# A change to a kernel

A Trainium2 kernel in Tile. Each change is traced through the code before it is run; then its result is given, and at the end why.

## The inputs

From the reference program:

~~~python
D_MODEL = 1024
BATCH = 1
SEQ = 1024
DEPTH = 1
PLE_DIM = 256
HEAD_DIM = 64
RWKV_HEADS = 8
RWKV_DIM = RWKV_HEADS * HEAD_DIM
DECAY_LORA = 64
ICLR_LORA = 64
GATE_LORA = 128
GN_EPS = 64e-5
ATTN_GROUPS = ((128, 1), (512, 4), (2048, 16))
HEADS_PER_GROUP = 4
ATTN_HEADS = HEADS_PER_GROUP * len(ATTN_GROUPS)
ATTN_DIM = ATTN_HEADS * HEAD_DIM
ATTN_OUT_DIM = HEADS_PER_GROUP * HEAD_DIM
BAND_BLOCK = 128
ROPE_THETA = 10000.0
NEG_INF = -1e30
D_FF = 2816
RMS_EPS = 1e-6
N_BRANCHES = 2
RWKV_COLS = 3 * RWKV_DIM + DECAY_LORA + ICLR_LORA + GATE_LORA
ATTN_COLS = 3 * ATTN_DIM
GATE_COLS = N_BRANCHES * D_MODEL
IN_COLS = RWKV_COLS + ATTN_COLS + GATE_COLS
kernel_name = 'hybrid_rwkv7_dilated_attn_macaron_block'
_first_inputs = setup_inputs
_narrow_inputs = setup_inputs
~~~

The reference program's inputs, by name, type and shape:

~~~text
x: float32 [1, 1024, 1024]
p: float32 [1, 1, 1024, 256]
positions: int32 [1, 1024]
ffn1_norm: float32 [1, 1024]
ffn1_w_gate: float32 [1, 1024, 2816]
ffn1_w_up: float32 [1, 1024, 2816]
ffn1_w_down: float32 [1, 2816, 1024]
mix_norm: float32 [1, 1024]
w_in: float32 [1, 1024, 6144]
rwkv_mu: float32 [1, 1792]
rwkv_w0: float32 [1, 512]
rwkv_w2: float32 [1, 64, 512]
rwkv_a0: float32 [1, 512]
rwkv_a2: float32 [1, 64, 512]
rwkv_g2: float32 [1, 128, 512]
rwkv_k_k: float32 [1, 512]
rwkv_k_a: float32 [1, 512]
rwkv_r_k: float32 [1, 8, 64]
rwkv_gn_w: float32 [1, 512]
rwkv_gn_b: float32 [1, 512]
q_norm: float32 [1, 64]
k_norm: float32 [1, 64]
w_br_rwkv: float32 [1, 512, 1024]
w_br_attn: float32 [1, 256, 1024]
w_out: float32 [1, 1024, 1024]
ffn2_norm: float32 [1, 1024]
ffn2_w_gate: float32 [1, 1024, 2816]
ffn2_w_up: float32 [1, 1024, 2816]
ffn2_w_down: float32 [1, 2816, 1024]
ple_norm: float32 [1, 1024]
ple_w_gate: float32 [1, 1024, 1024]
ple_w_proj: float32 [1, 256, 1024]
~~~

## The kernel

This version passes the check below. Parts that the changes do not touch are left out, as marked.

~~~python
from contextlib import ExitStack
import numpy as np
import concourse.bass as bass
import concourse.tile as tile
from concourse import mybir
from concourse._compat import with_exitstack
F32 = mybir.dt.float32
F32R = mybir.dt.float32r
I32 = mybir.dt.int32
AF = mybir.ActivationFunctionType
ALU = mybir.AluOpType
AX = mybir.AxisListType
PSUM = bass.MemoryType.PSUM
DRAM = bass.MemoryType.DRAM
P = 128
# ... lines 16 to 18 left out
KB = 8
FF = 2816
NFB = FF // P
HALF = 512
# ... lines 23 to 84 left out
def weave(streams, until, burst=0.9):
# ... lines 86 to 92 left out
    while streams and not until():
# ... lines 94 to 97 left out
        dense = [e for e in ok if e[0] == "F"]
        small_ok = [e for e in ok if e[0] != "F"]
# ... lines 100 to 121 left out
        if r[0]:
            hist.append((now, now + r[0], 1.0 if pick[0] == "F" else r[3] if len(r) > 3 else 0.3))
# ... lines 124 to 126 left out
        if pick[0] == "F":
# ... lines 128 to 131 left out
class K:
    def __init__(self, ctx, tc, a):
# ... lines 134 to 136 left out
        self.wp = ctx.enter_context(self.pool("wp"))
        self.dp = ctx.enter_context(tc.tile_pool(name="dp", bufs=1, space=DRAM))
# ... lines 139 to 146 left out
    def t(self, pool, shape, tag, dt=F32, bufs=None):
        kw = {} if bufs is None else {"bufs": bufs}
        return pool.tile(shape, dt, tag=tag, name=self.nm(tag), **kw)
# ... lines 150 to 184 left out
    def split(self, dst, src, lo_eng=None, hi_scale=None):
        nc = self.nc
        nc.scalar.activation(dst[:, 0], src, AF.Copy)
        (lo_eng or nc.vector).tensor_tensor(out=dst[:, 1], in0=src, in1=dst[:, 0].bitcast(F32), op=ALU.subtract)
    def wchunk(self, src, kdim, pool=None, tag="wsp", bufs=3):
# ... lines 190 to 193 left out
        sp = self.t(pool or self.wp, [P, 2, 1024], tag, dt=F32R, bufs=bufs)
        self.split(sp[:, :, :n], st[:, :n], lo_eng=nc.gpsimd)
# ... lines 196 to 201 left out
    def norm_sq(self, x, i, sp, junk=None):
# ... lines 203 to 218 left out
    def form(self, F, n, q):
        if n in F:
            return F[n][q]
        hp, fb = F["pools"]
        pool, tag = {1: (fb, "f1%d"), 2: (hp, "h%d0"), 3: (hp, "h%d1"), 4: (hp, "h%d0"), 5: (hp, "h%d1"), 6: (fb, "f6%d"),
                     7: (fb, "f7%d")}[n]
        F[n] = [self.t(pool, [P, 2, HALF], tag % (b + (4 if n in (4, 5) else 0)), dt=F32R) for b in range(4)]
        return F[n][q]
    def f32_slot(self, F, tag, shape):
        return self.t(F["pools"][1], shape, tag)
    def xnorm(self, x, hf, ss, sp, out):
# ... lines 230 to 233 left out
        for i in range(4):
# ... lines 235 to 239 left out
            xn.append(xt)
# ... lines 241 to 247 left out
    def forms_0(self, F, xn, gcol, nq, pp):
        V, A = self.nc.vector, self.nc.scalar
        F["B21"] = [self.f32_slot(F, f"f6{2 + q2}", [P, 2, HALF]) for q2 in range(2)]
        for q in range(4):
# ... lines 252 to 254 left out
            f = self.form(F, 2, q)
# ... lines 256 to 258 left out
            b21 = F["B21"][q // 2][:, q % 2]
# ... lines 260 to 263 left out
            self.split(self.form(F, 4, q), t)
            yield
    def forms_1(self, F, xn, gcol, fw, sp, pp):
        V, A, G = self.nc.vector, self.nc.scalar, self.nc.gpsimd
        b12, b11, b22, b21 = [], [], [], F["B21"]
        for q2 in range(2):
            b11.append(self.t(sp, [P, 2, HALF], "act", bufs=3))
            for q in range(2):
                f = F[2][2 * q2 + q]
                G.tensor_tensor(out=b11[q2][:, q], in0=f[:, 0].bitcast(F32), in1=f[:, 1].bitcast(F32), op=ALU.add)
        for q in range(4):
            g1, g2 = self.col(gcol, q), self.col(gcol, 4 + q)
            if q % 2 == 0:
                b12.append(self.t(self.wp, [P, 1024], "wst", bufs=2).rearrange("p (q f) -> p q f", q=2))
                b22.append(self.f32_slot(F, f"f6{q // 2}", [P, 2, HALF]))
# ... lines 279 to 284 left out
        def put(n, op, l, r):
            nonlocal flip
            for q2 in range(2):
# ... lines 288 to 292 left out
                for q in range(2):
                    flip = not flip
                    self.split(self.form(F, n, 2 * q2 + q), t[:, q], lo_eng=V if flip else G)
# ... lines 296 to 305 left out
    def st_raw(self, w, p, wr):
        R = self.t(wr, [P, 4, HALF], "wr", bufs=2)
# ... lines 308 to 331 left out
    def st_pre_ops(self, Rs, nq):
        G = self.nc.gpsimd
        out = []
        for R, tag in zip(Rs, ("nta", "ntb")):
# ... lines 336 to 338 left out
            self.split(X[:, :, 0], R[:, 3], lo_eng=G)
            self.split(X[:, :, 1], t, lo_eng=G)
            out.append({4: (X, 0), 2: (X, 1)})
        return out
    def ffn_up(self, wg, wu, F, R0, ops0, wr, nq, fw, sp, pp, actD, wd, forms):
        nc = self.nc
        V, A, G = nc.vector, nc.scalar, nc.gpsimd
# ... lines 346 to 348 left out
        def state(w, acts):
            s = S()
            s.gate, s.act, s.done, s.first = w == 0, acts, {}, acts is None
            return s
        def use(s, f, ts, v, eng):
            a = s.act[f][:, ts]
            if s.gate:
# ... lines 356 to 362 left out
        def mul(s, n, op):
# ... lines 364 to 366 left out
            self.st_mm(ps, op[n], F[n], True, True)
            return ps
        def mul_new(n2):
            items = []
            for s, n, op in n2:
                s.done[n] = self.gbank() if n == 2 else bank(n)
                items.append((s.done[n], op[n], F[n]))
            self.st_mm_new(items)
        def temp(s, tag):
            if not s.gate:
# ... lines 377 to 386 left out
        def M1(s, op):
# ... lines 388 to 390 left out
            E = V if s.first else G
# ... lines 392 to 429 left out
        def both(n):
            X = self.st_slot()
            if n == 3:
                for c in range(2):
                    self.split(X[:, :, c], R0[c][:, 0], lo_eng=G)
            else:
# ... lines 436 to 438 left out
                self.split(X, t, lo_eng=G)
# ... lines 440 to 458 left out
        def raw(i):
            if i < len(ms):
                p, w = ms[i]
                R[2 * p + w] = self.st_raw((wg, wu)[w], p, wr)
        def x3(r):
            X = self.st_slot()
            self.split(X, r[:, 0:4:3], lo_eng=G)
            return {3: (X, 0), 4: (X, 1)}
        def x4(r):
# ... lines 468 to 470 left out
            self.split(X[:, :, 0], t, lo_eng=G)
            return {1: (X, 0)}
        def x1(r):
# ... lines 474 to 476 left out
            self.split(X, t, lo_eng=G)
            return {5: (X, 0), 2: (X, 1)}
        def x2(r):
# ... lines 480 to 482 left out
            self.split(X, t, lo_eng=G)
# ... lines 484 to 492 left out
        for i, (p, w) in enumerate(ms):
            nop = {}
            nr = R.get(2 * p + w + 1)
            def nxt(f):
                if nr is not None:
                    nop.update(f(nr))
                elif f in (x3, x1):
                    step = 0 if f is x3 else 1
                    last[2][step] = self.down_forms0(last, step, F["pools"][0], nq)
# ... lines 502 to 517 left out
            if i == len(ms) - 2:
                last = self.down_first(actD, wd, wr)
# ... lines 520 to 523 left out
    def down_first(self, actD, wd, wr):
        b, a = (self.t(wr, [P, 4, HALF], "wr", bufs=2) for _ in range(2))
# ... lines 526 to 528 left out
    def down_aform(self, hp, n=None):
        self.nform = self.nform + 1 if n is None else n
        return self.t(hp, [P, 2, HALF], f"h{self.nform % 8}0", dt=F32R)
    def down_forms_53(self, hp, s, a, b, fives):
        V = self.nc.vector
        W = self.st_slot()
        V.tensor_tensor(out=s, in0=a[0], in1=a[1], op=ALU.add)
        X5, X3 = self.down_aform(hp, fives), self.down_aform(hp)
        self.split(X5, s)
        self.split(X3, a[0])
        V.tensor_tensor(out=b[0], in0=b[0], in1=b[1], op=ALU.subtract)
        self.split(W, b[2], lo_eng=self.nc.gpsimd)
        return {5: (X5, W[:, :, 1]), 3: (X3, W[:, :, 0])}
    def down_forms0(self, first, p, hp, nq):
        b, a, _ = first
        return self.down_forms_53(hp, self.t(nq, [P, HALF], ("nta", "ntb")[p]), (a[:, 2 * p], a[:, 2 * p + 1]),
                                  (b[:, 2 * p], b[:, 2 * p + 1], b[:, 2 * p:2 * p + 2]), 4 if p == 0 else None)
    def ffn_down(self, x, load_x, actD, wd, wr, hp, sp, pp, gcol, first, hT, hook, preload):
        nc = self.nc
        V, A, G = nc.vector, nc.scalar, nc.gpsimd
# ... lines 549 to 553 left out
        def load_a(th, par, t):
            m = 2 if (th, par) == (1, 1) else 4
            n = min(m, NP - m * t)
            if m == 2:
                d = self.t(hp, [P, 2, HALF], f"h{t}1")
            else:
                d = self.t(sp, [P, 4, HALF], "a2" if th != par else "a1", bufs=3)
            o = 2 * m * t + par
            nc.sync.dma_start(d[:, :n], actD[o:o + 2 * n - 1:2, :, th * HALF:(th + 1) * HALF].rearrange("c p f -> p c f"))
            for q in range(n):
                aa[th, par, m * t + q] = d[:, q]
        def load_b(g, b):
            p0 = per[g] * b
            n = min(per[g], NP - p0)
            R = self.t(wr, [P, 4, HALF], "wr", bufs=2)
# ... lines 569 to 577 left out
            if g == 1:
                W = self.t(self.wp, [P, 1024], "wst", bufs=2).rearrange("p (q n) -> p q n", q=2)
# ... lines 580 to 599 left out
        def add(eng, out, l, r, op=ALU.add):
            eng.tensor_tensor(out=out, in0=l, in1=r, op=op)
        def forms(g, p):
            a11, a12, a21, a22 = (aa.get((th, par, p)) for th in range(2) for par in range(2))
            b = bb[p]
            ws = lambda: self.t(sp, [P, HALF], "ws", bufs=2)
            if g == 0:
                return self.down_forms_53(hp, ws(), (a11, a12), b, None)
            W = self.st_slot()
            if g == 1:
                s = ws()
                add(V, s, a11, a22)
                X1, X4 = self.down_aform(hp), self.down_aform(hp)
                self.split(X1, s)
                self.split(X4, a22)
                add(V, b[0], b[0], b[3], ALU.subtract)
                add(V, b[1], b[1], b[3])
                self.split(W, b[2], lo_eng=G)
# ... lines 618 to 629 left out
            self.split(W[:, :, 0], s)
            self.split(W[:, :, 1], t, lo_eng=G)
# ... lines 632 to 634 left out
        def drain(n, i, ps):
            for th, c, sg in dest[n]:
                xs = x[4 * th + i][:, c * HALF:(c + 1) * HALF]
# ... lines 638 to 656 left out
        for s, (g, p) in enumerate(steps):
# ... lines 658 to 673 left out
            if g == 3:
                if p == 0:
                    xt = [self.t(hp, [P, D], f"h{6 + q}1") for q in range(2)] + [self.t(sp, [P, D], f"x{q}n") for q in "ab"]
                    xn = self.xnorm(x, 0, self.ss, sp, lambda i: xt[i])
                elif 2 <= p < 10:
                    hT[p - 2][0] = self.half(hp, p - 2, 0)
# ... lines 680 to 684 left out
    def rwkv(self, hT, sp, pp, filler):
# ... lines 686 to 709 left out
        def zblock(blk, W, hf, dst):
            ps = self.gbank()
            for kb in range(KB):
                self.mm3(ps, (W[:, 0, kb], W[:, 1, kb]), self.hs(hT, kb, hf * HALF, HALF), kb == 0, kb == KB - 1)
                if kb < KB - 1:
# ... lines 715 to 729 left out
        def zw(blk):
            return self.wchunk(w_in[:, blk * P:(blk + 1) * P].rearrange("(k p) n -> p k n", p=P), KB)
# ... lines 732 to 737 left out
        for hf in range(2):
# ... lines 739 to 753 left out
        def zstage(u):
# ... lines 755 to 761 left out
            for x in (1, 0, 2):
                W = zw(4 * x + hb)
# ... lines 764 to 790 left out
        weave([["B", sb()], ["C", sc()], ["A", sa()], ["F", sz()]] + filler, lambda: ("c", len(units) - 1) in done, BURST)
        return yT
    def wkv_a(self, env, hb, hf, u):
        nc = self.nc
        V, A, G, PE = nc.vector, nc.scalar, nc.gpsimd, nc.tensor
        ident = self.ident
        sp, pp, c = env["sp"], env["pp"], env["c"]
        lora, wl, hw0, ka2, rki, smask = (env[n] for n in ("lora", "wl", "hw0", "ka2", "rki", "smask"))
        fs = slice(hb * P, (hb + 1) * P)
        hsl = slice(hf * HALF, (hf + 1) * HALF)
# ... lines 801 to 804 left out
        PE.matmul(ps, lhsT=wl[0:64, fs], rhs=lora[0:64, hsl], start=True, stop=True)
        PE.matmul(ps2, lhsT=wl[64:128, fs], rhs=lora[64:128, hsl], start=True, stop=True)
        sg = self.t(sp, [P, 8, 65], "sg")
        G.memset(sg[:, :, 0:1], 0.0)
# ... lines 809 to 831 left out
        G.tensor_tensor(out=k, in0=k, in1=f, op=ALU.mult)
# ... lines 833 to 846 left out
        G.tensor_tensor(out=QR[:, :, 2:4], in0=p2(r), in1=Pe2[:, :, :, 1:65], op=ALU.mult)
# ... lines 848 to 882 left out
        at = self.t(sp, [64, 16, 16], "at")
# ... lines 884 to 889 left out
        G.memset(XT, 0.0)
        G.memset(XT.rearrange("p a b -> p (a b)")[:, 0:256:17], 1.0)
# ... lines 892 to 911 left out
        G.tensor_tensor(out=rk, in0=r, in1=k, op=ALU.mult)
# ... lines 913 to 938 left out
        G.memset(TT, 0.0)
# ... lines 940 to 945 left out
    def wkv_b(self, env, hb, hf, u):
        nc = self.nc
        V, A, G, PE = nc.vector, nc.scalar, nc.gpsimd, nc.tensor
        ident = self.ident
        sp, pp = env["sp"], env["pp"]
# ... lines 951 to 954 left out
        hsl = slice(hf * HALF, (hf + 1) * HALF)
# ... lines 956 to 1020 left out
        G.memset(N1[:, :, 16:32], 0.0)
# ... lines 1022 to 1041 left out
        if hf == 0:
            G.memset(S[:, 0], 0.0)
# ... lines 1044 to 1076 left out
    def wkv_c(self, env, hb, hf, u):
        nc = self.nc
        V, A, G, PE = nc.vector, nc.scalar, nc.gpsimd, nc.tensor
        ident = self.ident
        sp, pp = env["sp"], env["pp"]
# ... lines 1082 to 1085 left out
        hsl = slice(hf * HALF, (hf + 1) * HALF)
        vr = (slice(0, 64), slice(64, 128))
        gs = self.t(sp, [P, HALF], "gsl", bufs=1)
        nc.sync.dma_start(gs.rearrange("p (i f) -> p i f", i=4), gD[hsl, fs].rearrange("(i p) f -> p i f", p=P))
# ... lines 1090 to 1112 left out
        G.tensor_tensor(out=i4(yc), in0=i4(yc), in1=gn[:, 0:1].to_broadcast([P, 4, P]), op=ALU.mult)
        G.tensor_tensor(out=i4(yc), in0=i4(yc), in1=gn[:, 1:2].to_broadcast([P, 4, P]), op=ALU.add)
        for e in range(2):
            G.tensor_tensor(out=hs_(sq)[vr[e]], in0=UV[vr[e], :, e].rearrange("p i (h s) -> p i h s", h=2),
                            in1=bc(bon)[vr[e]], op=ALU.mult)
        G.tensor_tensor(out=yc, in0=yc, in1=sq, op=ALU.add)
# ... lines 1119 to 1125 left out
        nc.sync.dma_start(yT[hb, :, hsl], yo)
        yield 0.43, 0
    def gate_w(self, b, *to):
        c0 = GATE0 + b * P
        return self.wchunk(self.a["w_in"][:, c0:c0 + P].rearrange("(k p) n -> p k n", p=P), KB, *to)
    def gate(self, hT, W, b, hf, gD, st, more):
        ps = self.gbank()
        for kb in range(KB):
            self.mm3(ps, (W[:, 0, kb], W[:, 1, kb]), self.hs(hT, kb, hf * HALF, HALF), kb == 0, kb == KB - 1)
            if kb < KB - 1:
# ... lines 1136 to 1139 left out
    def gates(self, hT, sp, gD, blocks):
        for b in blocks:
            W = self.gate_w(b)
            for hf in range(2):
                st = self.t(sp, [P, HALF], "gst2", bufs=2)
                yield from self.gate(hT, W, b, hf, gD, st, hf == 0)
    def rope(self, sp, ta, tb):
        nc, a = self.nc, self.a
        V, A = nc.vector, nc.scalar
# ... lines 1149 to 1199 left out
    def qkv_tile(self, hT, W, tok, dst, more):
        ps = self.gbank(256)
        for kb in range(KB):
# ... lines 1203 to 1205 left out
            self.mm3(ps, (t[:, 0, tk], t[:, 1, tk]), (w[:, 0, kb % 4], w[:, 1, kb % 4]), kb == 0, kb == KB - 1)
            if kb % 2 and kb < KB - 1:
# ... lines 1208 to 1210 left out
    def qkv_first(self, hT, sp, rawD):
        for x in range(3):
            W = self.qkv_weights(0, x)
# ... lines 1214 to 1218 left out
    def qkv_gemm(self, hT, sp, sp1, env, vD):
        done = env["done"]
        for g in range(1, NG):
            for x in range(2):
                yield lambda: g == 1 and x == 0 or ("post", g - 1 + x, 1 - x, 1) in done
                W = self.qkv_weights(g, x)
# ... lines 1225 to 1231 left out
            W = self.qkv_weights(g, 2)
            if g == 1:
                vt = env["v"][g] = self.t(sp1, [P, NT, 256], "vt", bufs=2)
# ... lines 1235 to 1243 left out
            if g == 2:
                yield lambda: ("core", 0) in done
                vt = env["v"][g] = self.t(sp1, [P, NT, 256], "vt", bufs=2)
# ... lines 1247 to 1250 left out
    def qk_post(self, sp, sp1, pp, rawD, env):
        nc = self.nc
        V, A, G, PE = nc.vector, nc.scalar, nc.gpsimd, nc.tensor
        done = env["done"]
        for g in range(NG):
            yield lambda: g < 2 or ("core", g - 2) in done
            tr = [self.t(sp, [P, 2, T], f"qkT{qk}", bufs=2) for qk in range(2)]
            for n in range(4):
                qk, hf = (n % 2, n // 2) if g == 0 else (n // 2, n % 2)
                Ct, St = self.rt[qk]
                if g == 0:
                    raw = self.t(sp1, [P, T], f"ot{n % 2}").rearrange("p (i h d) -> p i h d", i=4, h=4)
# ... lines 1263 to 1273 left out
                G.tensor_tensor(out=t1, in0=raw, in1=bc(Ct, 0, 64), op=ALU.mult)
# ... lines 1275 to 1304 left out
    def unperm(self, dst, src, g, b):
        A = self.nc.scalar
# ... lines 1307 to 1316 left out
    def attn_core(self, sp, sp1, pp, cm, oD, stD, env):
        nc = self.nc
        V, A, G, PE = nc.vector, nc.scalar, nc.gpsimd, nc.tensor
        done = env["done"]
        for g in range(NG):
# ... lines 1322 to 1352 left out
            for j in range(NT):
# ... lines 1354 to 1363 left out
                yield 0.86 * nk, 0
                if j + 1 < NT:
                    if j == 3:
                        yield lambda: have(1)
                    scores(j + 1)
                    yield 0.43 * nks[j + 1], 0.3
                yield lambda: g == 0 or ("v", g, j) in done
                vt = env["v"][g]
                if j % 4 == 0:
                    po = [self.t(pp, [P, 4, P], "po", bufs=2) for _ in range(2)]
                for pr in range(2):
                    for h in range(2):
                        for kt in range(nk):
                            PE.matmul(po[pr][64 * h:64 * h + 64, j % 4],
                                      lhsT=vt[:, k0 // P + kt, (2 * pr + h) * 64:(2 * pr + h) * 64 + 64],
                                      rhs=PT[:, kt, 2 * pr + h], start=(kt == 0), stop=(kt == nk - 1))
                if j == 3:
                    ot = [self.t(sp1, [P, T], f"ot{pr}") for pr in range(2)]
                if j % 4 == 3:
                    for pr in range(2):
                        self.unperm(ot[pr], po[pr].rearrange("p j f -> p (j f)"), g, j // 4)
                yield 0.43 * nk, 1.0
            for pr in range(2):
                nc.sync.dma_start(oD[g, pr], ot[pr])
            for w in range(2):
                row = self.t(sp, [P, 4, 2 * P], "S", bufs=2)[0:4].rearrange("p h f -> p (h f)")
                for b in range(2):
                    pt = self.t(pp, [P, 4, P], "pt", bufs=2)
                    for q in range(4):
                        PE.transpose(pt[0:4, q], st[:, w, 4 * b + q], self.ident)
                    self.unperm(row, pt[0:4].rearrange("p j f -> p (j f)"), g, b)
                nc.sync.dma_start(stD[2 * g + w], row)
                yield 1.7, 0
            done.add(("core", g))
    def attn_combine(self, sp, oD, stD, fD, dst, out):
        nc = self.nc
        V, A, G = nc.vector, nc.scalar, nc.gpsimd
        ml = self.t(sp, [32, 6, P], "ml")
        nc.sync.dma_start(ml, stD.rearrange("w h (j f) -> (h j) w f", f=P))
        os_ = {}
        def load_o(hf, pr):
            o = os_[hf, pr] = self.t(sp, [P, 3, HALF], "ob", bufs=2)
            nc.sync.dma_start(o, oD[:, pr, :, hf * HALF:(hf + 1) * HALF].rearrange("g p f -> p g f"))
        load_o(0, 0)
        load_o(0, 1)
        m = [ml[:, 2 * g] for g in range(3)]
        l = [ml[:, 2 * g + 1] for g in range(3)]
        M = self.t(sp, [32, P], "cM")
        V.tensor_tensor(out=M, in0=m[0], in1=m[1], op=ALU.max)
        V.tensor_tensor(out=M, in0=M, in1=m[2], op=ALU.max)
        e = self.t(sp, [32, 3, P], "ce")
        for g in range(3):
            V.tensor_tensor(out=e[:, g], in0=m[g], in1=M, op=ALU.subtract)
        A.activation(e, e, AF.Exp)
        den = self.t(sp, [32, 3, P], "cden")
        for g in range(3):
            V.tensor_tensor(out=den[:, g], in0=e[:, g], in1=l[g], op=ALU.mult)
        V.tensor_tensor(out=M, in0=den[:, 0], in1=den[:, 1], op=ALU.add)
        V.tensor_tensor(out=M, in0=M, in1=den[:, 2], op=ALU.add)
        V.reciprocal(M, M)
        V.tensor_tensor(out=e, in0=e, in1=M[:, None].to_broadcast([32, 3, P]), op=ALU.mult)
        nc.sync.dma_start(fD.rearrange("g h (j f) -> (h j) g f", f=P), e)
        yield 0, 10
        for hf in range(2):
            hsl = slice(hf * HALF, (hf + 1) * HALF)
            for pr in range(2):
                if hf:
                    load_o(hf, pr)
                fb = self.t(sp, [P, 3, HALF], "fb", bufs=2)
                for h in range(2):
                    nc.sync.dma_start(fb[64 * h:64 * h + 64], fD[:, 2 * pr + h, hsl].partition_broadcast(64))
                o = os_[hf, pr]
                V.tensor_tensor(out=o[:, 0:2], in0=o[:, 0:2], in1=fb[:, 0:2], op=ALU.mult)
                G.tensor_tensor(out=o[:, 2], in0=o[:, 2], in1=fb[:, 2], op=ALU.mult)
                V.tensor_tensor(out=o[:, 0], in0=o[:, 0], in1=o[:, 1], op=ALU.add)
                V.tensor_tensor(out=o[:, 0], in0=o[:, 0], in1=o[:, 2], op=ALU.add)
                self.split(dst[pr][:, :, hsl], o[:, 0])
                yield 0, 4
            out["ya", hf] = True
    def branch_r(self, h2, yT, gateD, mx, out, ready):
# ... lines 1444 to 1450 stand in the diff
            nc.sync.dma_start(st, yT[hb])
            yr.append([self.half(h2, hb, hf) for hf in range(2)])
            for hf in range(2):
# ... lines 1454 to 1461 stand in the diff
                nc.sync.dma_start(th, gateD[b, :, hf * HALF:(hf + 1) * HALF])
                ps = self.gbank()
                for kb in range(4):
                    self.mm3(ps, (w[:, 0, kb], w[:, 1, kb]), self.hs(yr, kb, hf * HALF, HALF), kb == 0, kb == 3)
                    if kb < 3:
                        yield 0.65, 0, True
                nc.vector.scalar_tensor_tensor(out=rp[b // 2][hf][:, b % 2], in0=th, scalar=1.0, in1=ps, op0=ALU.add,
# ... lines 1469 to 1475 stand in the diff
        mT = out["mT"] = [[None, None] for _ in range(KB)]
        wa = [self.wchunk(a["w_br_attn"][:, q * 512:(q + 1) * 512].rearrange("(k p) n -> p k n", p=P), 2)
              for q in range(2)]
        for hf in range(2):
# ... lines 1480 to 1495 stand in the diff
        out["merged"] = True
    def half(self, h2, b, hf):
        return self.t(h2, [P, 2, HALF], f"h{b}{hf}", dt=F32R)
    def wcol(self, w, n, q, *to):
        return self.wchunk(w[q * 256:(q + 1) * 256, n * HALF:(n + 1) * HALF].rearrange("(k p) n -> p k n", p=P), 2, *to)
    def out_proj(self, mT, x, W, sp, pp, ready):
        nc = self.nc
        w_out = self.a["w_out"]
        W = [W, []]
        for n in range(2):
            ns = slice(n * HALF, (n + 1) * HALF)
            for i in range(NT):
                ps = self.t(pp, [P, HALF], "dn", bufs=3)
                for kb in range(KB):
                    w = W[n][kb // 2][:, :, kb % 2]
                    self.mm3(ps, self.hs(mT, kb, i * P, P), (w[:, 0], w[:, 1]), kb == 0, kb == KB - 1)
                nc.vector.scalar_tensor_tensor(out=x[i][:, ns], in0=ps, scalar=0.5, in1=x[i][:, ns], op0=ALU.mult,
                                               op1=ALU.add)
                if n == 0 and 1 <= i < 4:
                    W[1].append(self.wcol(w_out, 1, i - 1))
                elif n == 0 and i == NT - 1:
                    W[1].append(self.wcol(w_out, 1, 3, sp, "wo", 4))
                if n == 1:
                    ready(i)
    def ple_proj(self, sp, pp):
        nc, a = self.nc, self.a
        ppD = self.t(self.dp, [T, D], "ppD")
        pn = []
        for hf in range(2):
            t = self.t(sp, [P, 4, 256], "pn", bufs=2)
            nc.sync.dma_start(t, a["p"][hf * HALF:(hf + 1) * HALF].rearrange("(i p) f -> p i f", p=P))
            pn.append(t)
        Wp = [self.wchunk(a["ple_w_proj"][:, n * HALF:(n + 1) * HALF].rearrange("(k p) n -> p k n", p=P), 2)
              for n in range(2)]
        pT = self.t(sp, [P, 2, 2, T], "pT", dt=F32R)
        for hf in range(2):
            for kb in range(2):
                ps = self.t(pp, [P, HALF], "tr", bufs=3)
                for i in range(4):
                    nc.tensor.transpose(ps[:, i * P:(i + 1) * P], pn[hf][:, i, kb * P:(kb + 1) * P], self.ident)
                self.split(pT[:, kb, :, hf * HALF:(hf + 1) * HALF], ps)
        yield ppD
        for i in range(NT):
            ts_ = slice(i * P, (i + 1) * P)
            st = self.t(sp, [P, D], "pst", bufs=2)
            for n in range(2):
                ps = self.t(pp, [P, HALF], "dn", bufs=3)
                for kb in range(2):
                    self.mm3(ps, (pT[:, kb, 0, ts_], pT[:, kb, 1, ts_]), (Wp[n][:, 0, kb], Wp[n][:, 1, kb]), kb == 0, kb == 1)
                if n:
                    nc.vector.tensor_copy(st[:, n * HALF:(n + 1) * HALF], ps)
                else:
                    nc.scalar.activation(st[:, n * HALF:(n + 1) * HALF], ps, AF.Copy)
            nc.scalar.dma_start(ppD[ts_], st)
            if i >= 3:
                yield
    def ple(self, hT, x, ppD, out, W, xn, hp, wr, sp, pp):
        nc = self.nc
        V, A = nc.vector, nc.scalar
        W = {0: W}
        for n in range(2):
            ns = slice(n * HALF, (n + 1) * HALF)
            for i in range(NT):
                ts_ = slice(i * P, (i + 1) * P)
                pw = self.t(sp, [P, HALF], "x%sn" % "ab"[i % 2])
                nc.scalar.dma_start(pw, ppD[ts_, ns])
                ps = self.t(pp, [P, HALF], "dn", bufs=6)
                for kb in range(KB):
                    if n == 0 and i == 3:
                        hT[kb][1] = self.half(hp, kb, 1)
                        self.norm_kb(xn, kb, PC_NP, hT[kb][1], self.gbank())
                    w = W[n][kb // 2][:, :, kb % 2]
                    self.mm3(ps, self.hs(hT, kb, i * P, P), (w[:, 0], w[:, 1]), kb == 0, kb == KB - 1)
                sg = self.t(sp, [P, HALF], "ws", bufs=2)
                A.activation(sg, ps, AF.Sigmoid)
                V.tensor_tensor(out=sg, in0=sg, in1=pw, op=ALU.mult)
                V.tensor_tensor(out=sg, in0=sg, in1=x[i][:, ns], op=ALU.add)
                nc.sync.dma_start(out[ts_, ns], sg)
                if n == 0 and i == 2:
                    W[1] = [self.wcol(self.a["ple_w_gate"], 1, q, *((wr, "wr", 2) if q == 3 else ())) for q in range(4)]
    def mixer(self, hT, D_, gates0, hp, mx):
        nc = self.nc
        done = set()
        gates = self.gates(hT, mx, D_["gate"], range(gates0, 16))
        def fill():
            yield from take(gates, max(NFIRST - gates0, 0) * 16)
            yield from self.qkv_first(hT, mx, D_["raw"])
            done.add("raw0")
            yield from gates
            done.add("gates")
        filler = [["F", fill()]]
        with self.pool("rsp") as sp, self.pool("rpp", space=PSUM) as pp:
            D_["y"] = self.rwkv(hT, sp, pp, filler)
        with self.pool("as1") as sp1, self.pool("as2", side="right") as sp, self.pool("app", space=PSUM) as pp:
            cm = self.consts(sp, "cst_a")
            self.rt = []
            for qk in range(2):
                tt = [self.t(sp, [P, NT, 64], f"rope{qk}{w}") for w in range(2)]
                for w in range(2):
                    nc.scalar.dma_start(tt[w], self.ropeD[qk, w])
                self.rt.append(tt)
            env = dict(done=done, raw={}, qk={}, v={}, mx=mx)
            weave(filler, lambda: "raw0" in done)
            vt = self.t(sp1, [P, NT, 256], "vt", bufs=2)
            nc.scalar.dma_start(vt, D_["raw"][2])
            env["v"][0] = vt
            out = {}
            br = ["F", self.branch_r(hp, D_["y"], D_["gate"], mx, out, lambda: "gemm" in done and "gates" in done)]
            weave([["B", self.attn_core(sp, sp1, pp, cm, D_["o"], D_["st"], env)],
                   ["C", self.qk_post(sp, sp1, pp, D_["raw"], env)],
# ... lines 1606 to 1616 stand in the diff
    nc = tc.nc
    k = K(ctx, tc, a)
    k.setup()
    xD = [k.t(k.dp, [T, D], f"xD{q}") for q in range(2)]
    actD = [k.t(k.dp, [NFB, P, T], f"actD{q}") for q in range(2)]
    def x_slots(fb):
        return [k.t(fb, [P, D], f"f7{i}") for i in range(4)] + [k.t(fb, [P, D], f"f1{i}") for i in range(4)]
    def rows(i):
        return slice(i * P, (i + 1) * P)
    wrs, nqs, ops = ExitStack(), ExitStack(), ExitStack()
    wr = wrs.enter_context(k.pool("wr"))
    hps = ExitStack()
    hp = hps.enter_context(k.pool("hp", side="right"))
    with k.pool("fb", side="right") as fb, k.pool("f1p", space=PSUM) as pp, k.pool("nq") as nq:
        F = {"pools": (hp, fb)}
        x = x_slots(fb)
        wg, wu = a["ffn1_w_gate"], a["ffn1_w_up"]
        with k.pool("p0") as sp:
            pg = k.ple_proj(sp, pp)
            ppD = next(pg)
            for i in range(NT):
                nc.sync.dma_start(x[i], a["x"][rows(i)])
            k.setup_params(sp, pp)
            for i in range(4):
                k.norm_sq(x, i, nq)
            s0 = k.ss
            next(pg, None)
            R0 = [k.st_raw(w, 0, wr) for w in (wg, wu)]
            xn = k.xnorm(x, 0, s0, nq, lambda i: x[i])
            for i in range(4, NT):
                k.norm_sq(x, i, nq)
            xn1 = k.xnorm(x, 1, k.ss, nq, lambda i: x[4 + i])
            for _ in k.forms_0(F, xn, PC_N1, nq, pp):
                next(pg, None)
            ops0 = k.st_pre_ops(R0, nq)
            run_all(pg)
        with k.pool("fw") as fw, k.pool("fu") as sp:
            raws = k.ffn_up(wg, wu, F, R0, ops0, wr, nq, fw, sp, pp, actD[0], a["ffn1_w_down"], k.forms_1(F, xn1, PC_N1, fw, sp, pp))
    D_ = {n: k.t(k.dp, s, n) for n, s in (
        ("gate", [16, P, T]), ("raw", [3, P, NT, 256]), ("o", [NG, 2, P, T]), ("st", [2 * NG, 4, T]), ("f", [NG, 4, T]), ("v", [T, 256]))}
    hT = [[None, None] for _ in range(KB)]
    with k.pool("fd") as sp, k.pool("f1q", space=PSUM) as pp:
        x = [k.t(sp, [P, D], f"x{i}") for i in range(NT)]
        W = []
        def load_x(r):
            for i in r:
                nc.sync.dma_start(x[i], a["x"][rows(i)])
        rope = k.rope(sp, k.t(sp, [P, D], "xan"), k.t(sp, [P, D], "xbn"))
        def hook(g, p):
            if g < 2:
                run_all(take(rope, 1))
        def preload(p):
            if p in (5, 6, 9):
                W.append(k.gate_w(len(W), sp, "a2" if p == 6 else "a1", 3))
        xn = k.ffn_down(x, load_x, actD[0], a["ffn1_w_down"], wr, hp, sp, pp, PC_NM, raws, hT, hook, preload)
        gate = lambda b, hf: k.gate(hT, W[b], b, hf, D_["gate"], k.t(sp, [P, HALF], "ws", bufs=2), False)
        run_all(gate(0, 0))
        run_all(gate(1, 0))
        last = gate(2, 0)
        for kb in range(KB):
            hT[kb][1] = k.half(hp, kb, 1)
            k.norm_kb(xn, kb, PC_NM, hT[kb][1], k.t(pp, [P, HALF], "dn", bufs=6))
            next(last)
        run_all(last)
        for b in range(3):
            run_all(gate(b, 1))
        for i in range(NT):
            nc.sync.dma_start(xD[0][rows(i)], x[i])
    wrs.close()
    with k.pool("mx", side="right") as mx:
        out_, br = k.mixer(hT, D_, 3, hp, mx)
# ... lines 1688 to 1694 stand in the diff
        pp = up.enter_context(k.pool("f2p", space=PSUM))
        F = {"pools": (hp, fb)}
        x = x_slots(fb)
        for i in range(NT):
            nc.sync.dma_start(x[i], xD[0][rows(i)])
        st = {}
        def ready(i):
            k.norm_sq(x, i, nq)
            st[i // 4] = k.ss
            nc.scalar.dma_start(xD[1][rows(i)], x[i])
            if i == 3:
                st["R"] = [k.st_raw(w, 0, wr) for w in (wg, wu)]
            if i == 3:
                def slot(i):
                    if i < 2:
                        return k.t(fb, [P, D], f"f6{i}")
                    return k.t(k.wp, [P, D], "wst", bufs=2)
                xn = k.xnorm(x, 0, st[0], nq, slot)
                st["f"] = k.forms_0(F, xn, PC_N2, nq, pp)
            if 5 <= i < 7:
                next(st["f"])
            if i == 7:
                st["xn"] = k.xnorm(x, 1, st[1], nq, lambda i: k.t(fb, [P, D], f"f7{i}"))
                run_all(st["f"])
                st["ops"] = k.st_pre_ops(st["R"], nq)
        k.out_proj(mT, x, out_["W"], op, pp, ready)
        ops.close()
        with k.pool("fw2") as fw, k.pool("fu2") as sp:
            raws = k.ffn_up(wg, wu, F, st["R"], st["ops"], wr, nq, fw, sp, pp, actD[1], a["ffn2_w_down"], k.forms_1(F, st["xn"], PC_N2, fw, sp, pp))
    nqs.close()
    with k.pool("fd2") as sp, k.pool("f2q", space=PSUM) as pp:
        x = [k.t(sp, [P, D], f"x{i}") for i in range(NT)]
        hT = [[None, None] for _ in range(KB)]
        W = []
        def load_x(r):
            for i in r:
                nc.sync.dma_start(x[i], xD[1][rows(i)])
        def preload(p):
            if p in (5, 6, 9, 10):
                W.append(k.wcol(a["ple_w_gate"], 0, len(W), sp, "a1" if p % 4 == 1 else "a2", 3))
        xn = k.ffn_down(x, load_x, actD[1], a["ffn2_w_down"], wr, hp, sp, pp, PC_NP, raws, hT, lambda g, p: None, preload)
        k.ple(hT, x, ppD, out, W, xn, hp, wr, sp, pp)
    wrs.close()
    hps.close()
_SHAPES = {
    "x": (T, D), "p": (T, 256), "positions": (T,),
    "ffn1_norm": (D,), "ffn1_w_gate": (D, FF), "ffn1_w_up": (D, FF), "ffn1_w_down": (FF, D),
    "mix_norm": (D,), "w_in": (D, 6144),
    "rwkv_mu": (RWKV_COLS,), "rwkv_w0": (RW,), "rwkv_w2": (64, RW), "rwkv_a0": (RW,), "rwkv_a2": (64, RW),
    "rwkv_g2": (128, RW), "rwkv_k_k": (RW,), "rwkv_k_a": (RW,), "rwkv_r_k": (RW,), "rwkv_gn_w": (RW,),
    "rwkv_gn_b": (RW,), "q_norm": (64,), "k_norm": (64,),
    "w_br_rwkv": (RW, D), "w_br_attn": (256, D), "w_out": (D, D),
    "ffn2_norm": (D,), "ffn2_w_gate": (D, FF), "ffn2_w_up": (D, FF), "ffn2_w_down": (FF, D),
    "ple_norm": (D,), "ple_w_gate": (D, D), "ple_w_proj": (256, D),
}
def kernel(**inputs):
    import concourse.bacc as bacc
    from concourse.bass_utils import run_bass_kernel_spmd
    nc = bacc.Bacc("TRN2", target_bir_lowering=False, num_devices=1)
    arrays, a = {}, {}
    for name, shape in _SHAPES.items():
        arrays[name] = np.ascontiguousarray(np.asarray(inputs[name]).reshape(shape))
    arrays.update(CONST)
    for name, v in arrays.items():
        a[name] = nc.dram_tensor(name, v.shape, mybir.dt.from_np(v.dtype), kind="ExternalInput").ap()
    out = nc.dram_tensor("out", (T, D), F32, kind="ExternalOutput").ap()
    with tile.TileContext(nc) as tc:
        kernel_body(tc, a, out)
    r = run_bass_kernel_spmd(nc, [arrays], core_ids=[0])
    return np.asarray(r.results[0]["out"]).reshape(1, T, D)
~~~

## The check

Each version is built for the chip and then run in the instruction-level simulator with its race detector on. The run must end, and the outputs must be finite and agree with the reference within bounds. A version can fail by a data race, a semaphore race, a deadlock, NaN or inf, wrong values, a read of memory that it has not written, or a refusal by the build. The simulator fills memory that was never written with NaN and refuses most reads of bytes that still belong to an earlier tile. Tile gives a tile its slot at its first write; tiles of one tag take their slots in the order in which the code first writes them, while other ready work may be reordered; a deadlock over slots is found when the kernel is built.

## Change 1, to the kernel above

~~~diff
--- before.py
+++ after.py
@@ -1444,7 +1444,7 @@
         nc, a = self.nc, self.a
         yield ready
         wc = lambda q: self.wchunk(a["w_br_rwkv"][:, q * 256:(q + 1) * 256].rearrange("(k p) n -> p k n", p=P), 4)
-        W = [wc(0)]
+        W = [wc(q) for q in range(3)]
         yr = []
         for hb in range(4):
             st = self.t(self.wp, [P, T], "wst", bufs=2)
@@ -1454,8 +1454,8 @@
                 self.split(yr[hb][hf], st[:, hf * HALF:(hf + 1) * HALF])
         rp = out["rp"] = [[self.t(h2, [P, 2, HALF], f"h{4 + q}{hf}") for hf in range(2)] for q in range(4)]
         for b in range(KB):
-            if b % 2 == 0 and b < 6:
-                W.append(wc(b // 2 + 1))
+            if b == 2:
+                W.append(wc(3))
             w = W[b // 2][:, :, :, (b % 2) * P:(b % 2) * P + P]
             for hf in range(2):
                 th = self.t(mx, [P, HALF], "gst2", bufs=2)
@@ -1469,7 +1469,7 @@
                                                op1=ALU.mult)
                 yield 0.65, 0
         out["br"] = True
-    def merge_a(self, ya, h2, gateD, sp, out, op):
+    def merge_a(self, ya, h2, gateD, wr, out, op):
         nc, a = self.nc, self.a
         V, G = nc.vector, nc.gpsimd
         out["W"] = []
@@ -1480,16 +1480,19 @@
             hsl = slice(hf * HALF, (hf + 1) * HALF)
             yield lambda: ("ya", hf) in out and "br" in out
             for b in range(KB):
-                th = self.t(sp, [P, HALF], "tha", bufs=2)
-                nc.sync.dma_start(th, gateD[8 + b, :, hsl])
+                if b % 4 == 0:
+                    ths = self.t(wr, [P, 4, HALF], "wr", bufs=2)
+                    nc.sync.dma_start(ths, gateD[8 + b:12 + b, :, hsl].rearrange("c p f -> p c f"))
+                th = ths[:, b % 4]
                 pa = self.gbank()
                 for kb in range(2):
                     w = wa[b // 4][:, :, kb, (b % 4) * P:(b % 4) * P + P]
                     self.mm3(pa, (w[:, 0], w[:, 1]), (ya[kb][:, 0, hsl], ya[kb][:, 1, hsl]), kb == 0, kb == 1)
                 V.scalar_tensor_tensor(out=th, in0=th, scalar=1.0, in1=pa, op0=ALU.add, op1=ALU.mult)
-                G.tensor_tensor(out=th, in0=th, in1=out["rp"][b // 2][hf][:, b % 2], op=ALU.add)
+                rp = out["rp"][b // 2][hf][:, b % 2]
+                G.tensor_tensor(out=rp, in0=th, in1=rp, op=ALU.add)
                 mT[b][hf] = self.half(h2, b, hf)
-                self.split(mT[b][hf], th)
+                self.split(mT[b][hf], rp)
                 if hf and b % 2:
                     out["W"].append(self.wcol(a["w_out"], 0, b // 2, op, "wo", 4))
                 yield 1.3, 2.6
@@ -1606,11 +1609,11 @@
                    ["F", self.qkv_gemm(hT, sp, sp1, env, D_["v"])]] + filler + [br],
                   lambda: ("core", NG - 1) in done and "gates" in done)
         return out, br
-    def merged(self, h2, D_, out, br, op):
+    def merged(self, h2, D_, out, br, wr, op):
         with self.pool("mg", side="right") as sp1, self.pool("cb") as sp:
             ya = [self.t(sp1, [P, 2, T], f"ya{pr}", dt=F32R) for pr in range(2)]
             weave([["C", self.attn_combine(sp, D_["o"], D_["st"], D_["f"], ya, out)],
-                   ["F", self.merge_a(ya, h2, D_["gate"], sp1, out, op)], br], lambda: "merged" in out)
+                   ["F", self.merge_a(ya, h2, D_["gate"], wr, out, op)], br], lambda: "merged" in out)
         return out["mT"]
 @with_exitstack
 def kernel_body(ctx, tc, a, out):
@@ -1688,7 +1691,7 @@
         wr = wrs.enter_context(k.pool("wr2"))
         nq = nqs.enter_context(k.pool("nq2"))
         op = ops.enter_context(k.pool("op"))
-        mT = k.merged(hp, D_, out_, br, op)
+        mT = k.merged(hp, D_, out_, br, wr, op)
     wg, wu = a["ffn2_w_gate"], a["ffn2_w_up"]
     with ExitStack() as up:
         fb = up.enter_context(k.pool("fb2", side="right"))
~~~

### Trace

1. Hunks in the diff's order.
 - `branch_r`, first: `W = [wc(q) for q in range(3)]` makes three `wsp` weight tiles up front, each staged through `wst`, before the four `yT` loads that also use `wst`.
 - `branch_r`, second: `wc(3)` is now made at `b == 2`. The tiles made at b = 0, 2, 4 are gone.
 - `merge_a` signature: `sp` becomes `wr`.
 - `merge_a` body: the gate load becomes one `[P, 4, HALF]` tile of tag `wr` (two slots) per four blocks, and `th` is a slice of it. The Pool add now writes into `rp`, a slice of `out["rp"]`, and the split into `mT[b][hf]` reads `rp` instead of `th`.
 - `merged` and its call: `wr` is passed through.

2. `branch_r` weights. Does `W[b // 2]` always exist? b = 0, 1 use W[0]; b = 2, 3 use W[1]; b = 4, 5 use W[2]; b = 6, 7 use W[3], which is appended at b = 2. The index is sound. The tag `wsp` has three slots, so the fourth tile takes the slot of W[0], whose last reads are the matmuls of b = 1, traced before `wc(3)`. If `branch_r` is traced first, this closes at `if b == 2:`.

3. Order against `wa`. `merge_a` makes two `wsp` tiles at its start, before its first yield.
 - If `branch_r` has already passed `yield ready`, its three tiles come first. Then, if it has not yet reached `b == 2`, `wa[0]` waits for b = 1, `wa[1]` for b = 3, and `wc(3)` takes what W[2] frees after b = 5, in time for b = 6. No cycle.
 - If `merge_a` runs first, `wa[0]`, `wa[1]` and W[0] fill the three slots. The splits of W[1] and W[2] then wait for W[0] to be freed by b = 1, which needs `yr`. If both `wst` slots hold the staged data of W[1] and W[2], the `yT` load `st = self.t(self.wp, [P, T], "wst", bufs=2)` has no slot, and that is a cycle. The staging lines of `wchunk` and the picking rule of `weave` are left out, so this remains possible, not shown.

4. Gate loads. At b = 0 and b = 4 the source `gateD[8 + b:12 + b, :, hsl]` covers blocks 8 to 11 and 12 to 15 of `("gate", [16, P, T])`. Rearranged to `p c f` it is `[128, 4, 512]`, the shape of `ths`. For b = 3, `ths[:, 3]` is block 11; for b = 7, `ths[:, 3]` is block 15. These are the blocks that the removed `gateD[8 + b, :, hsl]` named.

5. Slots of `wr`. Four tiles are made in `merge_a` (two per `hf`) on two slots. The third waits for the reads of the first at b = 0 to 3 of `hf = 0`, which do not depend on it. The pool is opened as `wr = wrs.enter_context(k.pool("wr2"))` before `k.merged` is called, and `st_raw(w, 0, wr)` first uses it afterwards, from `ready`. The DMA destination is SBUF and every partition is dim 0. Nothing is wrong here.

6. Operands of the arithmetic. `V.scalar_tensor_tensor` reads one PSUM operand, `pa`, and writes `th` in SBUF. The Pool add reads `th` and `rp`, both SBUF, and writes `rp`; the Trainium skill bars GpSimd from PSUM. The in-place output has the same pattern as its input. `rp` is written in `branch_r` by `nc.vector.scalar_tensor_tensor(out=rp[b // 2][hf][:, b % 2], ...)`, and `merge_a` waits for `"br" in out`. The value split is the same sum as before.

7. Lifetime of `rp`. Its tiles are `self.t(h2, [P, 2, HALF], f"h{4 + q}{hf}")`, so q = 0, 1, 2, 3 have tags h4, h5, h6, h7 with the digit of `hf`. The merged tiles come from `half`: `self.t(h2, [P, 2, HALF], f"h{b}{hf}", dt=F32R)`. Both are called with `hp`, so for b = 4 to 7 `mT[b][hf]` uses the tag of `rp[b - 4][hf]`. Does each old tile finish before the new one is first written?
 - b = 0: `mT[0]` has tag h0, last used by `yr[0]`; it reads `rp[0]`, tag h4. Different tags.
 - b = 4: `mT[4]` has tag h4 and needs `rp[0]` freed. Its last reads are at b = 0, 1. The source is `rp[2]`, tag h6. Free.
 - b = 5: tag h5, old tile `rp[1]`, last read at b = 3. Free.
 - b = 6: tag h6, old tile `rp[2]`, last read at b = 5. The source is `rp[3]`. Free.
 - b = 7: tag h7, old tile `rp[3]`. The source is `out["rp"][3][hf][:, 1]`, which is also `rp[3]`, tag h7.

8. The b = 7 trip in order, `hf = 0`. The add writes `rp[3][0][:, 1]`. Then `mT[7][0] = self.half(h2, 7, 0)` names a tile of tag `h70`. `self.split(mT[7][hf], rp)` issues `nc.scalar.activation(dst[:, 0], src, AF.Copy)`, the first write of `mT[7][0]`, reading `rp[3][0]`, and then `tensor_tensor(out=dst[:, 1], in0=src, ...)`, which reads it again. A slot is freed only after every access to the old tile. The activation therefore needs a slot whose release waits for that activation itself and for the subtract behind it.
 The removed code had `th` as the source: the last access to `rp[3]` was then the Pool add, which does not wait for `mT[7]`.

9. Could tag `h70` have a second slot? Neither `half` nor the `rp` line passes `bufs`, and `hp` is opened as `k.pool("hp", side="right")`; the body of `pool` is left out. The sizes settle it. Each tile is 2 × 512 × 4 = 4096 bytes per partition.
 - During `ffn_up`, `hp` serves tags h0 to h7 with 0 and 1: 16 × 4096 = 65536 bytes. `form` names h{b}0 and h{b}1, with b + 4 for forms 4 and 5.
 - `fb` serves f1, f6 and f7, four each: 12 × 4096 = 49152 bytes.
 - One slot each gives 114688 bytes; two each would give 229376, above the roughly 208 KiB (212992 bytes) usable, before `wr`, `wp`, `nq` or `fw`.
 Both pools come from the same helper without a count, so the passing build implies one slot per tag.

10. Could reordering help? No. The two ends of the cycle are the same instruction, so no schedule separates them. Taking `hf = 1` first changes nothing either, as it has the same cycle on `h71`.

11. Weighing. The self-wait on `h70` at b = 7 is certain on every schedule and is met when the build allots slots. The `wsp` and `wst` cycle of step 3 depends on stream order and would show in the same way. No race, wrong value or illegal operand was found in the gate loads or the new add. The forecast is that slot allotment will find a deadlock at the split into `mT[7][0]`.

Verdict before the run: it deadlocks (chance of passing: 4 in 100).

### Result

The version deadlocked.

~~~text
DeadlockException: Deadlock detected!
Tile h70_2330_15174 (needed by I-15175, InstActivation from kernel.py::187) is waiting for a slot of tag 'h70' of pool 'hp' (bufs=1); all of that tag's slots are held by h70_2211_14504.
Tile h71_2354_15289 (needed by I-15290, InstActivation from kernel.py::187) is waiting for a slot of tag 'h71' of pool 'hp' (bufs=1); all of that tag's slots are held by h71_2212_14505.
Tile dn_2372_15410 (needed by I-15411, InstMatmult from kernel.py::199) is waiting for a slot of tag 'dn' of pool 'f2p' (bufs=3); all of that tag's slots are held by dn_2365_15322, dn_2366_15348, dn_2369_15379.
Tile wsp_2439_15920 (needed by I-15923, InstActivation from kernel.py::187) is waiting for a slot of tag 'wsp' of pool 'wp' (bufs=3); all of that tag's slots are held by wsp_2368_15376, wsp_2371_15407, wsp_2374_15438.
Tile wo_2380_15547 (needed by I-15548, InstActivation from kernel.py::187) is waiting for a slot of tag 'wo' of pool 'op' (bufs=4); all of that tag's slots are held by wo_2337_15205, wo_2343_15234, wo_2350_15265, wo_2356_15294.
Tile wr_2519_16329 (needed by I-16330, InstDMACopy from kernel.py::309) is waiting for a slot of tag 'wr' of pool 'wr2' (bufs=2); all of that tag's slots are held by wr_2390_15667, wr_2391_15670.
If the tiles on a line above must be live at the same time, raise bufs= for their tag or give some of them another tag.
  line 1764, in kernel: with tile.TileContext(nc) as tc:
~~~

## Trying a fix

Steps 7 and 8 hold this fault. `h70_2330_15174` is `mT[7][0]`, needed by the activation I-15175; `h70_2211_14504`, the holder of the one slot, is `rp[3][0]`, which that activation reads. `h71_2354_15289` and `h71_2212_14505` repeat it for `hf = 1`. Only block 7 needs another sum buffer.

~~~diff
--- before.py
+++ after.py
@@ -1491,7 +1491,8 @@
                 V.scalar_tensor_tensor(out=th, in0=th, scalar=1.0, in1=pa, op0=ALU.add, op1=ALU.mult)
                 rp = out["rp"][b // 2][hf][:, b % 2]
-                G.tensor_tensor(out=rp, in0=th, in1=rp, op=ALU.add)
+                sm = th if b == KB - 1 else rp
+                G.tensor_tensor(out=sm, in0=th, in1=rp, op=ALU.add)
                 mT[b][hf] = self.half(h2, b, hf)
-                self.split(mT[b][hf], rp)
+                self.split(mT[b][hf], sm)
                 if hf and b % 2:
                     out["W"].append(self.wcol(a["w_out"], 0, b // 2, op, "wo", 4))
~~~

At b = 7 the Pool add becomes the last access to `rp[3]`, and the split reads `th`, so the `h7` slot is released before `mT[7]` is written. Blocks 4 to 6 need only `rp[0]` to `rp[2]`, released by earlier splits. No tile is added; the `wr` slice merely lives until that split. The `dn`, `wsp`, `wo` and `wr` waits look like followers through `out_proj`, though a hidden second wait remains possible. The odds favour passing. Chance of passing: 91 in 100.

The patched version passed the check.

The run confirms that the version builds and passes with block 7 summed into `th`; the patched version was not run on a chip. The patch cures the fault. It gives up the sum in `rp` for one block of eight, and there the `wr` tile lives until the split has read it. Both edited lines ran together. The `dn`, `wsp`, `wo` and `wr` waits ended with the `h7` ones, so no second fault was behind them.

## Why change 1 failed

The deciding rule is in the check's statement: a tile gets its slot at its first write, and here the slot has one holder whose accesses must all finish first. Before the change the add wrote `th` and `split` read `th`, so no access to `rp[3]` waited for `mT[7]`. In the patched code nothing reads `rp[3]` once `mT[7]` is written, and in the other blocks the split never reads the tile whose slot it takes, so one block's other buffer is enough.

On a chip. The build stops while the instructions are being ordered, so no program exists and nothing reaches a chip.

The trace in hindsight. The forecast was right. Steps 7 and 8 decided it, and they hold.

Step 9 inferred one slot per tag with the body of `pool` left out; the message settles it with `bufs=1`, and the sums of that step recount correctly.

Step 3's `wsp` and `wst` doubt rested on the unseen staging lines of `wchunk` and the picking rule of `weave`. The patched version keeps that code and builds, so the cycle does not arise in the order built; other stream orders were not run.

To carry over. When a change makes a copy or split read a tile instead of a separate buffer, compare the tag and slot count of its source and destination in every trip of the loop. With one slot, a source that is another tile of the destination's tag in the same pool cannot be freed before the destination is written. The same holds for any instruction that first writes a tile, and with more slots when every one is held by a tile that this instruction, or one that must come after it, still reads.
